# A change to a kernel

A Trainium2 kernel in raw Bass. Each change is traced through the code before it is run; then its result is given, and at the end why.

## The inputs

From the reference program:

~~~python
D_MODEL = 1024
BATCH = 1
SEQ = 512
DEPTH = 2
CHUNK = 64
N_MIXERS = 2
N_A = (DEPTH + 1) // 2
N_B = DEPTH // 2
D_RNN = D_MODEL
RG_BLOCKS = 4
RG_BW = D_RNN // RG_BLOCKS
CONV_W = 4
RG_C = 8.0
SB_HEADS = 16
SB_HEAD_DIM = D_MODEL // SB_HEADS
Q_BLOCK = 128
D_FF = int(math.ceil(8 * D_MODEL / 3 / 256) * 256)
RMS_EPS = 1e-6
DEPTH_2 = 1
GRID_W = 64
HEAD_DIM = 64
NA_HEADS = 8
NA_KH_MAX = 8
NA_KW = 16
NA_QBLK = 16
NA_BAND = 2 * NA_KW
NA_W = NA_HEADS * HEAD_DIM
GQA_HEADS = 8
GQA_KV_HEADS = 2
GQA_QBLK = 128
ROPE_THETA = 10000.0
GQA_Q_W = GQA_HEADS * HEAD_DIM
GQA_KV_W = GQA_KV_HEADS * HEAD_DIM
MEM_TOKENS = 256
MEM_HEADS = 4
MEM_HEAD_DIM = 128
MEM_W = MEM_HEADS * MEM_HEAD_DIM
N_BRANCH = 3
BRANCH_WIDTH = 512
GATE_W = N_BRANCH * D_MODEL
IN_W = 3 * NA_W + GQA_Q_W + 2 * GQA_KV_W + MEM_W + GATE_W
N_EXPERTS = 16
EC_CAPACITY_FACTOR = 2
D_FF_EXPERT = 1024
LN_EPS = 1e-5
DN_ALPHA = (2 * DEPTH_2) ** 0.25
DN_BETA = (8 * DEPTH_2) ** -0.25
NEG_INF = -1e30
def setup_inputs(seed=0):
    out = dict(first_inputs(seed))
    for name, value in second_inputs(seed + 1).items():
        if name != "x":
            out[name + "_2"] = value
    return out
def setup_inputs(seed=0):
    import zlib
    import numpy as np
    out = dict(_drawn_inputs(seed))
    spreads = {}
    factors = {'norm_mix_g': 2.92,
     'a_b_r': 8.0,
     'a_b_i': 8.0,
     'b_gate_2': 8.0,
     'na_rpb_2': 29.273,
     'gqa_q_gain_2': 8.0,
     'gqa_k_gain_2': 8.0,
     'ln2_b_2': 2.75}
    for name, (base, spread) in spreads.items():
        noise = np.random.default_rng([zlib.crc32(name.encode()), seed]).standard_normal(out[name].shape)
        drawn = base * np.exp(spread * noise) if base else spread * noise
        out[name] = __import__('jax').numpy.asarray(drawn.astype(out[name].dtype))
    for name, factor in factors.items():
        out[name] = (out[name] * factor).astype(out[name].dtype)
    return out
~~~

## The kernel

This version passes the check below. Parts that the changes do not touch are left out, as marked.

~~~python
import math
from collections import namedtuple
from contextlib import ExitStack
import numpy as np
import concourse.bass as bass
from concourse import mybir
F = mybir.dt.float32
R = mybir.dt.float32r
B16 = mybir.dt.bfloat16
ALU = mybir.AluOpType
ACT = mybir.ActivationFunctionType
AX = mybir.AxisListType
T = 512
D = 1024
DC = 8
FF = 2816
FH = 11
# ... lines 18 to 20 left out
NRAW = 6
# ... lines 22 to 27 stand in the diff
NRING = 16
# ... lines 29 to 40 left out
NVEC = _at
# ... lines 42 to 48 left out
NORMS = (("gmix", 0), ("gffn", 0), ("gmix", 8), ("gffn", 8), ("gfin", 0))
# ... lines 50 to 52 left out
class Signal:
    def __init__(self, sem, known, step=1):
        self.sem, self.known, self.step, self.n, self.at = sem, known, step, 0, {}
    def did(self, *event):
        self.n += self.step
        self.at[event] = self.n
        return self.sem, self.step
    def also(self, *event):
        self.at[event] = self.n
    def __call__(self, *event):
        return self.sem, self.known[event] if self.known is not None else 1
Group = namedtuple("Group", "units total n rhs fresh k0")
Part = namedtuple("Part", "u first tiles ends")
class Order:
    def __init__(self):
# ... lines 68 to 74 stand in the diff
        b = self.free.pop(0)
        self.bank[key], self.before[key] = b, self.freed.get(b)
    def release(self, key, signal, *event):
        b = self.bank[key]
        assert b not in self.free
        self.freed[b] = (signal, event)
        self.free.append(b)
    def only(self, *which):
        self.free = list(which)
    def unit(self, name, idx, tiles):
        self.units.append((name, idx, tiles))
        return len(self.units) - 1
    def group(self, key, units, rhs, fresh=False, n=T, k0=0):
        parts = [u if isinstance(u, Part) else Part(self.unit(*u), 0, u[2], True) for u in units]
        self.groups[key] = Group(parts, sum(p.tiles for p in parts), n, rhs, fresh, k0)
        self.claim(*key)
    def tiles(self, key, k0, k1):
        g, k = self.groups[key], 0
# ... lines 93 to 100 stand in the diff
        self.group(key, units, rhs, fresh, n, k0)
        self.tiles(key, 0, self.groups[key].total)
    def lin_steps(self, key, units, rhs, done, fresh=False, n=T, size=4):
        self.group(key, units, rhs, fresh, n)
        total = self.groups[key].total
        for k in range(0, total, size):
            self.tiles(key, k, min(k + size, total))
            if k + size >= total:
                done()
# ... lines 110 to 115 stand in the diff
            next(gen, None)
def finish(gen):
    for _ in gen:
        pass
def rglru_order(o):
    def x(c):
        o.lin(("x", c), [("win", (8 + c,), 8)], "h")
    def x_scaled(c):
        o.add("x_scaled", c)
        o.release(("x", c), "scaled", "x", c)
# ... lines 126 to 132 stand in the diff
        o.add("gates", n, u)
# ... lines 134 to 148 left out
    def out(c, last):
# ... lines 150 to 157 stand in the diff
    halves = [("win", (8, slice(None), slice(4 * i, 4 * i + 4)), 4) for i in range(2)]
    o.group(("x", 0), halves, "h", True)
# ... lines 160 to 272 left out
    o.release(("rs", n), "root", "rs", n)
# ... lines 274 to 301 stand in the diff
            for i in range(3):
# ... lines 303 to 356 left out
        o.freed[b] = ("soft", ("t", DC - 1, b // 3))
    o.only(0, 1, 2, 3, 4, 5, 6, 7)
# ... lines 359 to 377 stand in the diff
            halves()
            o.tiles(key, 1, 8)
        else:
            key = ("out", 1, c, "last")
            o.lin(key, [Part(u, c % 4 // 2, 1, c % 4 == 2)], "o", fresh=c == 0, k0=DC - 1)
# ... lines 383 to 390 stand in the diff
    o.claim("mask2")
# ... lines 392 to 403 left out
        o.bank[key], o.before[key] = b, obank[b]
# ... lines 405 to 410 left out
    def gate(g, d, size=4):
# ... lines 412 to 416 left out
    def branch(g, d, size=4):
# ... lines 418 to 423 left out
    def branches(g, size=4):
# ... lines 425 to 438 left out
        units = [(g, u) for g in groups for u in range(g["n"])]
# ... lines 440 to 460 left out
    def rope(name, tile, size=4):
# ... lines 462 to 489 left out
    for h in range(4):
# ... lines 491 to 496 left out
        o.release(("mk", h), "scaled", "mk", h)
    for t in range(2):
# ... lines 499 to 505 stand in the diff
# ... lines 506 to 636 left out
        o.freed[b] = obank[b]
# ... lines 638 to 646 left out
# ... lines 647 to 653 stand in the diff
def experts_order(o, us):
# ... lines 655 to 781 left out
        for half in range(2):
# ... lines 783 to 855 left out
    for half in range(2):
        for c in range(0, DC, 2):
            o.add("out", half, c)
def whole_order():
# ... lines 860 to 864 left out
# ... lines 865 to 870 stand in the diff
    S = {}
    with ExitStack() as ctx:
        def sb(name, shape, dt=F, cx=None):
            return (cx or ctx).enter_context(nc.sbuf_tensor(name, shape, dt))
        def signal(name, step=1):
            S[name] = Signal(ctx.enter_context(nc.semaphore("s_" + name)), plan[name] if plan is not None else None, step)
            return S[name]
        PS = ctx.enter_context(nc.psum_tensor("PS", [128, 8, 512], F))
        X = sb("X", [128, DC, T])
# ... lines 880 to 885 left out
        SM = sb("SM", [128, 16])
# ... lines 887 to 889 left out
        RS = sb("RS", [128, T], F, dense)
# ... lines 891 to 893 left out
        HH = sb("HH", [128, DC, T], R, dense)
        HL = sb("HL", [128, DC, T], R, dense)
        RAW = [sb(f"RAW{i}", [128, 1024], F, dense) for i in range(NLATE)]
# ... lines 897 to 900 left out
        WH = [sb(f"WH{i}", [128, 1024], R, dense) for i in range(NSPL)]
        WL = [sb(f"WL{i}", [128, 1024], R, dense) for i in range(NSPL)]
        GX = sb("GX", [128, 2, T], F, dense)
        ph = ExitStack()
# ... lines 905 to 917 left out
        WM = sb("WM", [128, T], R, pa)
        pa.close()
# ... lines 920 to 925 stand in the diff
            ML[l] = sb(f"ML{l}", [128, FH, T], R, ph)
# ... lines 927 to 932 stand in the diff
        OL = sb("OL", [128, DC, T], R, ph)
        QK = [sb(f"QK{i}", [128, 3, T], F, ph) for i in range(2)]
# ... lines 935 to 939 left out
        ph = ExitStack()
        YP = [sb(f"YP{i}", [128, 2, 4, T], R, ph) for i in range(2)]
        ACC = sb("ACC", [128, DC, T], F, ph)
# ... lines 943 to 957 left out
        PG = [sb(f"PG{i}", [128, T], F, pg) for i in range(4)]
# ... lines 959 to 961 left out
        NV, BI = [None] * 2, [None] * 2
# ... lines 963 to 973 left out
        GH = sb("GH", [128, DC, T], R, ph)
        GL = sb("GL", [128, DC, T], R, ph)
# ... lines 976 to 996 left out
        PE = sb("PE", [128, 4, 256], R, px)
        HG = [sb("HG", [128, 512], F, px)[:, :], C[:, CST["ones"] + 2048:CST["ones"] + 2560]]
        HT = [t.rearrange("p (c n) -> p c n", n=128) for t in HG]
        late = [sb(f"SL{i}", [128, 2048], F, px) for i in (15, 10, 11)]
# ... lines 1001 to 1010 left out
        SL = early + late + once + x_slots
# ... lines 1012 to 1014 left out
        SD = sb("SD", [128, 3, 4], F, px)
# ... lines 1016 to 1020 left out
        d_raw = [signal(f"d_raw{i}", 16) for i in range(NRAW)]
# ... lines 1022 to 1025 left out
        lin, red, att, tr, ex = (signal(n) for n in ("lin", "red", "att", "tr", "ex"))
        whs, hi, sq, root, gate, soft, prob, turn, silu, yout, xnat, lnx = (signal(n) for n in (
            "whs", "hi", "sq", "root", "gate", "soft", "prob", "turn", "silu", "yout", "xnat", "lnx"))
        wlo, summed, lo, rsv, scaled, conv, xup, turned, stick, smax, masked, gated, roped, route, xs, mul, ln = (
# ... lines 1030 to 1035 stand in the diff
            return C[:, CST[n] + a:CST[n] + a + w]
# ... lines 1037 to 1044 left out
        RQ = {f"q{c}": AF[:, 8 * (c % 2):8 * (c % 2) + 8] for c in range(4)}
        ROPE = {"k": (KS[:, 0, :], KS[:, 1, :])}
        for c in range(4):
            ROPE[f"q{c}"] = YP[1][:, 0, c, :], YP[1][:, 1, c, :]
# ... lines 1049 to 1056 stand in the diff
            return PS[:, o.bank[key], :]
# ... lines 1058 to 1065 left out
        def freed(*key):
            name, event = o.before[key]
            return S[name](*event)
# ... lines 1069 to 1083 left out
        where.update((i, j) for j, i in enumerate(ring))
        issue = ring[:NEARLY] + [SPARE[0][0]] + ring[NEARLY:NEARLY + 2] + [SPARE[1][0], SPARE[2][0]] + ring[NEARLY + 2:]
        turns = [where[i] for i in range(len(SL))]
        for i in range(len(SL), len(loads)):
            while i > spare.get(turns[0], i):
                turns.pop(0)
            where[i] = turns.pop(0)
            turns.append(where[i])
# ... lines 1092 to 1104 stand in the diff
                    src = src.rearrange("c p n -> p c n")
                elif by_k or name == "wout" and isinstance(idx[0], slice):
                    src = src.rearrange("c p a n -> p c a n")
# ... lines 1108 to 1114 stand in the diff
                    e.wait_ge(*lin(*o.last(("br", 0, DC - 1))))
                elif n == 7:
                    e.wait_ge(*lo("g", DC - 1))
# ... lines 1118 to 1142 left out
                else:
                    dst = SL[j][:, :].rearrange("p (e f n) -> p e f n", e=2, f=2)
# ... lines 1145 to 1152 left out
        def pool_program(e):
# ... lines 1154 to 1156 left out
                e.memset(XB[i][:, 0:4], 0.0).then_inc(*pool.did("pad", i))
# ... lines 1158 to 1163 stand in the diff
                    e.tensor_tensor(RI[p][:, 1, :], RI[p][:, 1, :], XC[2 * (n % 2) + p][:, :], ALU.mult).then_inc(
# ... lines 1165 to 1203 left out
                elif kind == "x_turn":
                    tb, = a
                    e.wait_ge(*tr("xt", tb, 1))
                    e.wait_ge(*hi("xh", tb))
                    e.tensor_tensor(XL[:, tb, :], XF[:, tb, :], XH[:, tb, :].bitcast(F), ALU.subtract).then_inc(
                        *xnl.did(tb))
                elif kind == "branch" and a[0] == 1:
# ... lines 1211 to 1220 stand in the diff
                e.wait_ge(*sa(n, c - 1))
                e.tensor_tensor(SA[:, :], SA[:, :], SQ[:, c % 2, :], ALU.add).then_inc(*sa.did(n, c))
        def x_ready(e, n, c):
            if n == 0:
                e.wait_ge(*d_x[c]())
            else:
# ... lines 1227 to 1237 stand in the diff
            e.wait_ge(*smax("m", *key))
            e.activation(P, Sc, ACT.Exp, bias=SM[:, 4 * k + 1:4 * k + 2], scale=scale,
                         accum_out=SM[:, 4 * k + 2:4 * k + 3]).then_inc(*prob.did(*key))
        def act_turn(e, key, dst, n):
            e.wait_ge(*tr(*key))
            e.activation(dst, bank(*key)[:, 0:128 * n].rearrange("p (j q) -> p j q", j=n), ACT.Copy).then_inc(
                *turn.did(*key))
        def act_program(e):
            for c in range(DC):
                e.dma_start(X[:, c, :], I["x"][:, c, :]).then_inc(*d_x[c].did())
            for kind, *a in o.steps:
# ... lines 1249 to 1252 left out
                elif kind == "high":
                    n, c = a
                    name, i = NORMS[n]
# ... lines 1256 to 1266 stand in the diff
                    for c in range(DC):
                        e.activation(S0[:, c, :], X[:, c, :], ACT.Square).then_inc(*sq.did(0, c))
                    e.activation(SM[:, 0:1], vec("eps", 0), ACT.Sqrt).then_inc(*gate.did("lam", 3))
# ... lines 1270 to 1323 left out
                elif kind == "gelu":
                    n, = a
                    for p in range(2):
                        e.wait_ge(*scaled("gt", 2 * n + p))
                        e.activation(GG[p][:, :], GG[p][:, :], ACT.Gelu_apprx_tanh).then_inc(*gate.did("gelu", n, p))
                elif kind == "scan_out":
                    n, *ps = a
                    for p in ps or range(2):
                        e.wait_ge(*conv("y", n, p))
# ... lines 1333 to 1340 stand in the diff
                elif kind == "scores":
                    c, _ = a
# ... lines 1343 to 1539 left out
                elif kind == "out" and a[1] % 4 == 0:
                    half, c = a
                    e.wait_ge(*tr("ot", half, c))
                    for y in range(2):
                        e.activation(X[:, c + y, 256 * half:256 * half + 256], bank("ot", half, c)[:, 256 * y:256 * y + 256],
                                     ACT.Identity, bias=vec("l2b", c + y), scale=vec("l2g", c + y)).then_inc(
                            *lnx.did("out", half, c + y))
                    if half and c == 4:
                        for z in (0, 4):
                            e.wait_ge(*lnx("out", 1, z + 1))
                            e.dma_start(OUT[z:z + 2, :, 256:512].rearrange("c p n -> p c n"), X[:, z:z + 2, 256:512]).then_inc(
# ... lines 1551 to 1559 stand in the diff
        def dve_scaled(e, dst, src, done, event, m=1.0, r=None):
            r = RS[:, 0:T] if r is None else r
            e.wait_ge(*lin(*done))
            if m == 1.0:
                e.tensor_tensor(dst, src, r, ALU.mult).then_inc(*scaled.did(*event))
            else:
                e.scalar_tensor_tensor(out=dst, in0=src, scalar=m, in1=r, op0=ALU.mult, op1=ALU.mult).then_inc(
                    *scaled.did(*event))
# ... lines 1568 to 1580 left out
        def dve_program(e):
            for kind, *a in o.steps:
# ... lines 1583 to 1586 left out
# ... lines 1587 to 1596 stand in the diff
# ... lines 1597 to 1665 left out
                elif kind == "add_x":
# ... lines 1667 to 1669 left out
                    e.wait_ge(*lin(*o.last(key)))
                    if m == 1.0:
                        e.tensor_tensor(X[:, c, :], X[:, c, :], bank(*key), ALU.add).then_inc(*xup.did(*key))
                    else:
                        e.scalar_tensor_tensor(out=X[:, c, :], in0=bank(*key), scalar=m, in1=X[:, c, :], op0=ALU.mult,
# ... lines 1675 to 1687 stand in the diff
# ... lines 1688 to 1955 left out
                    e.tensor_reduce(m4, lg, AX.X, ALU.add).then_inc(*route.did("sum"))
# ... lines 1957 to 1994 left out
                    e.tensor_tensor(PQ[:, :], bank("pos")[:, 0:128], CH[:, :].bitcast(F), ALU.mult).then_inc(
                        *route.did("pq"))
# ... lines 1997 to 2058 left out
                elif kind == "out" and a[1] % 4:
                    half, c = a
                    e.wait_ge(*tr("ot", half, c))
                    for y in range(2):
                        e.tensor_scalar(X[:, c + y, 256 * half:256 * half + 256], bank("ot", half, c)[:, 256 * y:256 * y + 256],
                                        vec("l2g", c + y), vec("l2b", c + y), ALU.mult, ALU.add).then_inc(
                            *ln.did("out", half, c + y))
        def pe_tiles(e, key, k0, k1):
# ... lines 2067 to 2073 stand in the diff
                            e.wait_ge(*wlo("u", u))
                        if k == 0 and o.before[key]:
                            e.wait_ge(*freed(*key))
                        xh, xl = pe_operand(e, g, key, g.k0 + k)
# ... lines 2078 to 2081 left out
                        if t == nt - 1 and ends:
                            m.then_inc(*lin.did("u", u))
                            if k == g.total - 1:
                                lin.also("g", *key)
# ... lines 2086 to 2091 stand in the diff
                    e.wait_ge(*lo("h", {"x": 0, "g": 1 + 2 * key[1], "qkv": 2, "qm": 4}[key[0]], k))
                return HH[:, k, :], HL[:, k, :]
            if g.rhs == "y":
                if g.fresh:
                    e.wait_ge(*lo("y", k))
# ... lines 2097 to 2122 left out
        def pe_program(e):
# ... lines 2124 to 2129 stand in the diff
                        m = e.matmul(bank("warm0"), WM[:, 0:128], WM[:, :], start=True, stop=True)
# ... lines 2131 to 2141 left out
                        *red.did("rs", n))
# ... lines 2143 to 2149 stand in the diff
                            if o.before["ri", n, p, w]:
# ... lines 2151 to 2219 left out
                elif kind == "natural":
# ... lines 2221 to 2225 left out
                    else:
                        _, c, j = key
                        e.wait_ge(*scaled("nv", c))
                        pe_turn(e, key, [NB[:, cb, 128 * hf:128 * hf + 128] for cb in (2 * j, 2 * j + 1) for hf in range(2)])
                elif kind == "mv":
# ... lines 2231 to 2237 stand in the diff
                            mh, ml = (M[:, k, 128 * t:128 * t + 128] for M in (MMH, MML))
# ... lines 2239 to 2345 left out
                elif kind == "residual":
                    for tb in range(4):
                        for h in range(2):
                            if o.before["mix", tb, h]:
                                e.wait_ge(*freed("mix", tb, h))
                            for c in range(4):
                                if tb == 0:
                                    e.wait_ge(*xup("final", 4 * h + c))
                                e.matmul(bank("mix", tb, h)[:, 128 * c:128 * c + 128], rows(tb, h)[:, c, :], ident,
# ... lines 2355 to 2361 stand in the diff
                    for tb in tbs:
                        xh, xl = (G[:, k, 128 * tb:128 * tb + 128] for G in (GH, GL))
# ... lines 2364 to 2614 left out
    half = 32
# ... lines 2616 to 2623 left out
        st = np.clip(col - 8, 0, 48)
# ... lines 2625 to 2635 left out
    vec = np.zeros((128, NVEC), np.float32)
# ... lines 2637 to 2676 left out
        "wg": np.stack([_tiles(w) for w in f["ffn_w_gate"]]),
        "wu": np.stack([_tiles(w) for w in f["ffn_w_up"]]),
        "wd": np.stack([np.stack([_tiles(w[:1408]), _tiles(w[1408:])]) for w in wd]),
        "wqkv": _tiles(f["b_w_qkv"][0]),
        "wbo": _tiles(f["b_w_out"][0]),
# ... lines 2682 to 2705 left out
~~~

## The check

Each version is built for the chip and then run in the instruction-level simulator with its race detector on. The run must end, and the outputs must be finite and agree with the reference within bounds. A version can fail by a data race, a semaphore race, a deadlock, NaN or inf, wrong values, a read of memory that it has not written, or a refusal by the build. The simulator fills memory that was never written with NaN and refuses most reads of bytes that still belong to an earlier tile. The race detector takes semaphore waits and drains, with what follows from them, as order. Queue order serves between TensorE's matmuls and transposes, except in the row-tile case below; on another engine it does not order a compute instruction's write after an earlier compute instruction's read, whatever the distance. It also counts as data races, when nothing orders them, two engines on one PSUM bank and 32-partition quadrant, reads included; two matmuls from different row tiles of one tiling mode into one bank and quadrant; and two Pool instructions in which different Q7 cores both read or both write the same 16 partitions, the cores being counted from each operand's start partition. A wait on an engine's compute instruction covers its earlier compute instructions. Most reads of SBUF or PSUM bytes last written under another tensor's name are refused, padding included.

## Change 1, to the kernel above

~~~diff
--- before.py
+++ after.py
@@ -22,6 +22,8 @@
 NLATE = 4
 NSPL = 3
 AHEAD = 2
+HALVES = 2 * NSPL
+W11, T1, T3, W22, W21, T2, T4 = range(7)
 NE = 16
 CAP = 64
 NEARLY = 10
@@ -68,7 +70,7 @@
         self.steps, self.units, self.groups = [], [], {}
         self.bank, self.before = {}, {}
         self.free, self.freed = list(range(8)), {}
-        self.rounded, self.parted = set(), set()
+        self.rounded, self.parted, self.first_unit = set(), set(), {}
     def add(self, *step):
         self.steps.append(step)
     def claim(self, *key):
@@ -93,8 +95,8 @@
         for p in g.units:
             a, b = max(k, k0), min(k + p.tiles, k1)
             if a < b:
-                if a == k and p.first == 0 and p.u + AHEAD not in self.parted:
-                    self.add("split_low" if p.u + AHEAD in self.rounded else "split", p.u + AHEAD)
+                if a == k and p.first == 0:
+                    self.add("ahead", p.u)
                 self.add("mm", key, a, b)
             k += p.tiles
     def lin(self, key, units, rhs, fresh=False, n=T, k0=0):
@@ -110,6 +112,39 @@
             yield
     def last(self, key):
         return "g", *key
+    def size(self, u):
+        return 1 if self.units[u][0] == "st" else 2
+    def settle(self):
+        self.pos, p = [], 0
+        for u in range(len(self.units)):
+            p += p % self.size(u)
+            self.pos.append(p)
+            p += self.size(u)
+        steps, self.steps, v = self.steps, [], AHEAD
+        for s in steps:
+            if s[0] != "ahead":
+                self.steps.append(s)
+                continue
+            while v < len(self.units) and self.pos[v] + self.size(v) <= self.pos[s[1]] + HALVES:
+                self.split(v)
+                v += 1
+    def split(self, u):
+        name, idx, _ = self.units[u]
+        if name != "st":
+            if u not in self.parted:
+                self.add("split_low" if u in self.rounded else "split", u)
+            return
+        l, i, j = idx
+        if i % FH == 0 and j == W11:
+            self.add("sum", l, i, T1)
+            self.add("sum", l, i, T3)
+        self.add("split", u)
+        if j == T1:
+            self.add("sum", l, i, T2)
+        elif j == W21:
+            self.add("sum", l, i, T4)
+        elif j in (T2, T4) and (i + 1) % FH:
+            self.add("sum", l, i + 1, T1 if j == T2 else T3)
 def step(gen, n=1):
     for _ in range(n):
         if gen is not None:
@@ -126,7 +161,7 @@
     def gates(n):
         u = len(o.units)
         o.units.append(("wri", (n,), 8))
-        o.add("split", u + AHEAD)
+        o.add("ahead", u)
         for p in range(2):
             for w in range(2):
                 o.claim("ri", n, p, w)
@@ -150,8 +185,7 @@
         key = ("out", 0, c, "last") if last else ("out", 0, c)
         add_x(o, key, c)
         if last or c > 3:
-            o.add("high", 1, c)
-            o.add("low", 1, c)
+            normal(o, 1, c)
     o.claim("warm0")
     o.add("warm0")
     o.release(("warm0",), "red", "warm0")
@@ -274,28 +308,63 @@
 def add_x(o, key, c, mul=1.0):
     o.add("add_x", key, c, mul)
     o.release(key, "xup", *key)
+def normal(o, n, c):
+    o.add("high", n, c)
+    if n in (1, 3):
+        o.add("differ" if c < 4 else "combine", n, c % 4)
+    o.add("low", n, c)
+    if n in (1, 3) and c > 3:
+        o.add("combine_low", n, c % 4)
 def ffn_order(o, layer, norm):
+    def outputs(i):
+        o.add("outputs", layer, i)
+        for b in "cba":
+            o.release((b, layer, i), "scaled", b, layer, i)
     for half in range(2):
         for f in range(FH):
             i = half * FH + f
-            o.lin(("g", layer, i), [("wg", (layer, i), 8)], "h", fresh=i == 0)
-            o.group(("u", layer, i), [("wu", (layer, i), 8)], "h")
-            k = 6 if layer else 4
-            o.tiles(("u", layer, i), 0, k)
+            u = [o.unit("st", (layer, i, j), 4) for j in range(7)][0]
+            o.first_unit[layer, i] = u
+            three = sorted(o.free[:2]) + o.free[2:3]
+            for b, n in zip("abc", three):
+                o.free.remove(n)
+                o.bank[b, layer, i], o.before[b, layer, i] = n, o.freed.get(n)
+            def product(j, k0=0, k1=4):
+                if k0 == 0:
+                    o.add("ahead", u + j)
+                o.add("product", layer, i, j, k0, k1)
+            product(W11)
             if i == 0:
+                product(T1, 0, 3)
+                o.add("first", layer, i)
+                product(T3, 0, 3)
+                product(W21, 0, 3)
+                for j in (T1, T3, W21):
+                    product(j, 3, 4)
+                product(W22)
+                product(T2)
                 rest(o, norm - 1)
-            o.tiles(("u", layer, i), k, 8)
-            o.add("swiglu", layer, half, f)
-            o.release(("g", layer, i), "scaled", "g", layer, i)
-            o.release(("u", layer, i), "scaled", "u", layer, i)
+            else:
+                if f:
+                    outputs(i - 1)
+                product(T1)
+                o.add("first", layer, i)
+                product(T3)
+                if f:
+                    o.add("swiglu", layer, half, f - 1)
+                product(W22)
+                product(W21)
+                product(T2)
+            product(T4)
+        outputs(i)
+        o.add("swiglu", layer, half, f)
         for c in range(DC):
             key = ("d", layer, half, c)
             o.lin(key, [("wd", (layer, half, c, slice(None), slice(0, 6)), 6),
                         ("wd", (layer, half, c, slice(None), slice(6, 11)), 5)], ("m", layer, half), fresh=c == 0)
             add_x(o, key, c)
             if half == 1:
-                o.add("high", norm, c)
-                o.add("low", norm, c)
+                normal(o, norm, c)
 def sb_order(o):
     def project():
         for c in range(DC):
@@ -359,19 +428,13 @@
     added = []
     def halves():
         while added:
-            c = added.pop(0)
-            o.add("high", 3, c)
-            o.add("low", 3, c)
+            normal(o, 3, added.pop(0))
     for c in range(DC):
         key = ("out", 1, c)
         if c % 4 == 0:
             u = o.unit("wbo", (slice(c, c + 3, 2), slice(None), DC - 1), 2)
         if c == DC - 1:
-            o.group(key, [("wbo", (c,), 8)], "o")
-            u = len(o.units) - 1 + AHEAD
-            o.parted.add(u)
-            o.add("split_high", u)
-            o.tiles(key, 0, 8)
+            o.lin(key, [("wbo", (c,), 8)], "o")
         elif c % 2:
             o.group(key, [("wbo", (c,), 8)], "o")
             o.tiles(key, 0, 1)
@@ -383,8 +446,6 @@
         add_x(o, key, c)
         added.append(c)
     halves()
-    o.add("split_low", u)
-    o.awaited = u
 def mixer2_order(o):
     o.late = len(o.units)
     o.claim("mask")
@@ -499,7 +560,7 @@
         o.claim("mv", t)
     for j in range(4):
         u = o.unit("wmkv", (slice(4, 8), slice(None), slice(2 * j, 2 * j + 2)), 8)
-        o.add("split", u + AHEAD)
+        o.add("ahead", u)
         o.add("mv", j, u)
         if j > 1:
             step(kg, 1)
@@ -647,7 +708,7 @@
     us = []
     for k in range(DC):
         us.append(o.unit("w2o", (slice(None), slice(None), k), 8))
-        o.add("split", us[k] + AHEAD)
+        o.add("ahead", us[k])
         if k < 5:
             o.add("mix", k, us[k], range(4), (0, 1))
     return us
@@ -865,6 +926,7 @@
     us = mixer2_order(o)
     o.n_dense = len(o.units)
     experts_order(o, us)
+    o.settle()
     return o
 def program(nc, I, OUT, plan, stop=None):
     o = whole_order()
@@ -920,6 +982,7 @@
         TA = [sb(f"TA{i}", [128, 3, T], F, ph) for i in range(2)]
         ph.close()
         MH, ML, G1, S1, U1 = [None] * 2, [None] * 2, [None] * 2, [None] * 2, [None] * 2
+        SH, SO = [None] * 2, [None] * 2
         for l in range(2):
             ph = ExitStack()
             MH[l] = sb(f"MH{l}", [128, FH, T], R, ph)
@@ -927,6 +990,8 @@
             G1[l] = sb(f"G1{l}", [128, 2, T], F, ph)
             S1[l] = sb(f"S1{l}", [128, 2, T], F, ph)
             U1[l] = sb(f"U1{l}", [128, 2, T], F, ph)
+            SH[l] = sb(f"SH{l}", [128, 4, 3, 256], R, ph)
+            SO[l] = sb(f"SO{l}", [128, 4, 3, 256], R, ph)
             ph.close()
         ph = ExitStack()
         OH = sb("OH", [128, DC, T], R, ph)
@@ -1030,6 +1095,7 @@
             signal(n) for n in ("wlo", "summed", "lo", "rsv", "scaled", "conv", "xup", "turned", "stick", "smax",
                                 "masked", "gated", "roped", "route", "xs", "mul", "ln"))
         sa, pool, acc, xnl, back = (signal(n) for n in ("sa", "pool", "acc", "xnl", "back"))
+        wsum, differ, comb, kept = (signal(n) for n in ("wsum", "differ", "comb", "kept"))
         def vec(n, i=0):
             return V[:, VEC[n] + i:VEC[n] + i + 1]
         def cst(n, a=0, w=128):
@@ -1049,8 +1115,28 @@
         BEFORE = {"q0": "k", "q1": "q0", "q2": "q1", "q3": "q2"}
         NT = [t[:, :].rearrange("p (j n) -> p j n", n=128) for t in (ST, SA)]
         units, nu = o.units, len(o.units)
-        raw_of = [u % NRAW if u < o.late else (u - o.late) % NLATE for u in range(nu)]
-        user = [max((v for v in range(u) if raw_of[v] == raw_of[u]), default=None) for u in range(nu)]
+        fetch, fetch_of = [], {}
+        for u, (name, idx, nt) in enumerate(units):
+            if u == o.late:
+                late_fetch = len(fetch)
+            if name != "st":
+                fetch_of[u] = len(fetch)
+                fetch.append((u, name, idx, nt, u))
+            elif idx[2] == W11:
+                l, i, _ = idx
+                fetch_of["g", l, i], fetch_of["u", l, i] = len(fetch), len(fetch) + 1
+                fetch.append((("g", l, i), "wg", (l, i), 8, u + T4))
+                fetch.append((("u", l, i), "wu", (l, i), 8, u + T2))
+        raw_of = {f[0]: n % NRAW if n < late_fetch else (n - late_fetch) % NLATE for n, f in enumerate(fetch)}
+        before_in, last_by = [], {}
+        for f in fetch:
+            before_in.append(last_by.get(raw_of[f[0]]))
+            last_by[raw_of[f[0]]] = f[4]
+        held, holder = [], {}
+        for u in range(nu):
+            mine = [(o.pos[u] + x) % HALVES for x in range(o.size(u))]
+            held.append(sorted({holder[h] for h in mine if h in holder}))
+            holder.update((h, u) for h in mine)
         def rows(tb, h):
             return X[:, 4 * h:4 * h + 4, 128 * tb:128 * tb + 128]
         def bank(*key):
@@ -1092,13 +1178,23 @@
             issue.append(i)
         def slot(i):
             return where[i]
+        def split_slot(W, u):
+            h = o.pos[u] % HALVES
+            return W[h // 2][:, 512 * (h % 2):512 * (h % 2) + 512 * o.size(u)]
+        def weights(l, i, which):
+            g, up = (RAW[raw_of[m, l, i]] for m in "gu")
+            return {W11: g[:, 0:512], T2: g[:, 0:512], W21: g[:, 512:1024], T4: g[:, 512:1024], W22: up[:, 512:1024],
+                    T3: up[:, 0:512], T1: GX[:, i % 2, :]}[which]
+        def unscaled(u):
+            name, idx, nt = units[u]
+            return weights(*idx) if name == "st" else RAW[raw_of[u]][:, 0:nt * 128]
         def sp_program(e):
             e.dma_start(V[:, :], I["vec"]).then_inc(*d_vec.did())
-            for u, (name, idx, nt) in enumerate(units):
-                if u == 2:
+            for n, (u, name, idx, nt, _) in enumerate(fetch):
+                if n == 2:
                     e.wait_ge(*d_x[2]())
-                if user[u] is not None:
-                    e.wait_ge(*wlo("u", user[u]))
+                if before_in[n] is not None:
+                    e.wait_ge(*wlo("u", before_in[n]))
                 src = I[name][idx]
                 by_k = name == "wmkv" and len(idx) == 3
                 if name in ("wbo", "w2o") and len(idx) == 3 and isinstance(idx[2], int):
@@ -1108,7 +1204,7 @@
                 dst = RAW[raw_of[u]][:, 0:nt * 128]
                 dst = (dst.rearrange("p (c a b) -> p c a b", c=4, a=2) if by_k or name == "wout" and isinstance(idx[0], slice)
                        else dst.rearrange("p (a b) -> p a b", a=nt))
-                e.dma_start(dst, src).then_inc(*d_raw[raw_of[u]].did(u))
+                e.dma_start(dst, src).then_inc(*d_raw[raw_of[u]].did(*(u if isinstance(u, tuple) else (u,))))
             for n, i in enumerate(issue):
                 j, src = slot(i), loads[i]
                 if n == 0:
@@ -1158,6 +1254,20 @@
             for kind, *a in o.steps:
                 if kind == "high" and a[0]:
                     pool_norm(e, *a)
+                elif kind == "differ":
+                    n, m = a
+                    x_ready(e, n, m)
+                    e.tensor_tensor(S1[n // 2][:, m // 2, 256 * (m % 2):256 * (m % 2) + 256], X[:, m, 256:512], X[:, m, 0:256],
+                                    ALU.subtract).then_inc(*differ.did(n, m))
+                elif kind == "sum":
+                    pool_sum(e, *a)
+                elif kind == "outputs":
+                    l, i = a
+                    G, U = G1[l][:, i % 2, 256:512], U1[l][:, i % 2, :]
+                    e.wait_ge(*scaled("c", l, i))
+                    e.tensor_tensor(G, G, RS[:, 256:512], ALU.mult).then_inc(*pool.did("fg", l, i))
+                    e.wait_ge(*scaled("b", l, i))
+                    e.tensor_tensor(U, U, RS[:, :], ALU.mult).then_inc(*pool.did("fu", l, i))
                 elif kind == "sigmoid" and a[2] == 1:
                     n, p, _ = a
                     e.wait_ge(*gate("ri", n, p, 1))
@@ -1211,10 +1321,27 @@
                     _, d = a
                     e.wait_ge(*gated("br", 1, d))
                     e.tensor_tensor(ACC[:, d, :], ACC[:, d, :], GX[:, d % 2, :], ALU.add).then_inc(*acc.did(1, d))
+        def pool_sum(e, l, i, which):
+            u, W = o.first_unit[l, i], [weights(l, i, w) for w in range(7)]
+            if which == T1:
+                e.wait_ge(*d_raw[raw_of["g", l, i]]("g", l, i))
+                e.wait_ge(*d_raw[raw_of["u", l, i]]("u", l, i))
+                before = (l, i - 2) if i > 1 else (l - 1, 2 * FH + i - 2)
+                if before in o.first_unit:
+                    e.wait_ge(*wlo("u", o.first_unit[before] + T1))
+                e.tensor_tensor(W[T1], W[W11], RAW[raw_of["u", l, i]][:, 0:512], ALU.add).then_inc(*wsum.did(l, i, T1))
+            elif which == T3:
+                e.tensor_tensor(W[T3], RAW[raw_of["u", l, i]][:, 0:512], W[W22], ALU.add).then_inc(*wsum.did(l, i, T3))
+            elif which == T2:
+                e.wait_ge(*wlo("u", u + W11))
+                e.wait_ge(*wsum(l, i, T3))
+                e.tensor_tensor(W[T2], W[T3], W[W11], ALU.add).then_inc(*wsum.did(l, i, T2))
+            else:
+                e.wait_ge(*wlo("u", u + W21))
+                e.wait_ge(*wsum(l, i, T2))
+                e.tensor_tensor(W[T4], W[T2], W[W21], ALU.add).then_inc(*wsum.did(l, i, T4))
         def pool_norm(e, n, c):
             e.wait_ge(*sq(n, c))
-            if (n, c) == (3, 5):
-                e.wait_ge(*wlo("u", o.awaited))
             if c == 0:
                 e.tensor_copy(SA[:, :], SQ[:, 0, :]).then_inc(*sa.did(n, 0))
             else:
@@ -1227,11 +1354,18 @@
                 e.wait_ge(*xup(*((None, ("out", 0, c) if c > 3 else ("out", 0, c, "last"), ("d", 0, 1, c), ("out", 1, c) if c % 2 else ("out", 1, c, "last"),
                                   ("d", 1, 1, c))[n])))
         def act_split(e, u):
-            n = units[u][2] * 128
-            e.wait_ge(*d_raw[raw_of[u]](u))
-            if u >= NSPL:
-                e.wait_ge(*lin("u", u - NSPL))
-            e.activation(WH[u % NSPL][:, 0:n], RAW[raw_of[u]][:, 0:n], ACT.Copy).then_inc(*whs.did("u", u))
+            name, idx, nt = units[u]
+            n = nt * 128
+            if name != "st":
+                e.wait_ge(*d_raw[raw_of[u]](u))
+            elif idx[2] in (W11, W21, W22):
+                m = ("u" if idx[2] == W22 else "g", *idx[:2])
+                e.wait_ge(*d_raw[raw_of[m]](*m))
+            else:
+                e.wait_ge(*wsum(*idx))
+            for v in held[u]:
+                e.wait_ge(*lin("u", v))
+            e.activation(split_slot(WH, u)[:, 0:n], unscaled(u), ACT.Copy).then_inc(*whs.did("u", u))
         def act_softmax(e, key, P, Sc, k, scale, free):
             if free is not None:
                 e.wait_ge(*free)
@@ -1256,11 +1390,29 @@
                     x_ready(e, n, c)
                     if n + c == 0:
                         e.wait_ge(*d_vec())
-                    e.activation(HH[:, c, :], X[:, c, :], ACT.Copy, scale=vec(name, i + c)).then_inc(*hi.did("h", n, c))
+                    w = slice(0, 256 if n in (1, 3) and c < 4 else T)
+                    e.activation(HH[:, c, w], X[:, c, w], ACT.Copy, scale=vec(name, i + c)).then_inc(*hi.did("h", n, c))
                     if n:
                         if c >= 2:
                             e.wait_ge(*sa(n, c - 2))
                         e.activation(SQ[:, c % 2, :], X[:, c, :], ACT.Square).then_inc(*sq.did(n, c))
+                elif kind == "combine":
+                    n, m = a
+                    l, (name, i) = n // 2, NORMS[n]
+                    e.wait_ge(*differ(n, m))
+                    e.activation(SH[l][:, m, 2, :], S1[l][:, m // 2, 256 * (m % 2):256 * (m % 2) + 256], ACT.Copy,
+                                 scale=vec(name, i + m)).then_inc(*hi.did("s3", n, m))
+                    e.wait_ge(*comb("n2", n, m))
+                    e.activation(SH[l][:, m, 0:2, :].rearrange("p a n -> p (a n)"), G1[l][:, m % 2, :], ACT.Copy).then_inc(
+                        *hi.did("n52", n, m))
+                    e.wait_ge(*comb("n3", n, m))
+                    e.activation(HH[:, m, 256:512], U1[l][:, m % 2, 0:256], ACT.Copy).then_inc(*hi.did("n3", n, m))
+                elif kind == "first":
+                    l, i = a
+                    if i == 0:
+                        e.wait_ge(*lo("s", 1 + 2 * l, 3))
+                    e.wait_ge(*lin("u", o.first_unit[l, i] + W11))
+                    e.activation(S1[l][:, i % 2, 0:256], bank("a", l, i)[:, 0:256], ACT.Copy).then_inc(*kept.did(l, i))
                 elif kind == "squares":
                     e.dma_start(C[:, :], I["cst"]).then_inc(*d_cst.did("c"))
                     e.dma_start(WRT[:, :, :], I["wrt"]).then_inc(*d_cst.did())
@@ -1333,8 +1485,10 @@
                         e.activation(YH[:, 2 * n + p, :], TA[p][:, 1, :], ACT.Copy).then_inc(*hi.did("y", 2 * n + p))
                 elif kind == "swiglu":
                     l, half, f = a
-                    z, i = f % 2, half * FH + f
-                    e.wait_ge(*scaled("g", l, i))
+                    i = half * FH + f
+                    z = i % 2
+                    e.wait_ge(*scaled("a", l, i))
+                    e.wait_ge(*pool("fg", l, i))
                     e.activation(S1[l][:, z, :], G1[l][:, z, :], ACT.Silu).then_inc(*silu.did("f", l, i))
                     e.wait_ge(*mul("f", l, i))
                     e.activation(MH[l][:, f, :], U1[l][:, z, :], ACT.Copy).then_inc(*hi.did("m", l, half, f))
@@ -1551,9 +1705,9 @@
                                 *d_end.did(1, z))
         def dve_split(e, u):
             n = units[u][2] * 128
-            wh, wl, raw = WH[u % NSPL][:, 0:n], WL[u % NSPL][:, 0:n], RAW[raw_of[u]][:, 0:n]
+            wh, wl = (split_slot(W, u)[:, 0:n] for W in (WH, WL))
             e.wait_ge(*whs("u", u))
-            e.tensor_tensor(wl, raw, wh.bitcast(F), ALU.subtract).then_inc(*wlo.did("u", u))
+            e.tensor_tensor(wl, unscaled(u), wh.bitcast(F), ALU.subtract).then_inc(*wlo.did("u", u))
         def dve_low(e, dst, src, high, *event):
             e.wait_ge(*hi(*event))
             e.tensor_tensor(dst, src, high.bitcast(F), ALU.subtract).then_inc(*lo.did(*event))
@@ -1587,10 +1741,42 @@
                 elif kind == "low":
                     n, c = a
                     name, i = NORMS[n]
+                    w = slice(0, 256 if n in (1, 3) and c < 4 else T)
                     e.wait_ge(*hi("h", n, c))
-                    e.scalar_tensor_tensor(out=HL[:, c, :], in0=X[:, c, :], scalar=vec(name, i + c),
-                                           in1=HH[:, c, :].bitcast(F), op0=ALU.mult, op1=ALU.subtract).then_inc(
+                    e.scalar_tensor_tensor(out=HL[:, c, w], in0=X[:, c, w], scalar=vec(name, i + c),
+                                           in1=HH[:, c, w].bitcast(F), op0=ALU.mult, op1=ALU.subtract).then_inc(
                         *lo.did("h", n, c))
+                elif kind == "combine":
+                    n, m = a
+                    c, l, (name, i) = m + 4, n // 2, NORMS[n]
+                    gm, gc = vec(name, i + m), vec(name, i + c)
+                    n5, n2 = G1[l][:, m % 2, 0:256], G1[l][:, m % 2, 256:512]
+                    n3, x22 = U1[l][:, m % 2, 0:256], U1[l][:, m % 2, 256:512]
+                    x_ready(e, n, c)
+                    e.tensor_scalar(x22, X[:, c, 256:512], gc, None, ALU.mult).then_inc(*comb.did("x22", n, m))
+                    e.wait_ge(*comb("x22", n, m))
+                    e.scalar_tensor_tensor(out=n5, in0=X[:, m, 256:512], scalar=gm, in1=x22, op0=ALU.mult,
+                                           op1=ALU.subtract).then_inc(*comb.did("n5", n, m))
+                    e.wait_ge(*comb("n5", n, m))
+                    e.scalar_tensor_tensor(out=n2, in0=X[:, m, 0:256], scalar=gm, in1=n5, op0=ALU.mult,
+                                           op1=ALU.subtract).then_inc(*comb.did("n2", n, m))
+                    e.wait_ge(*comb("n2", n, m))
+                    e.scalar_tensor_tensor(out=n3, in0=X[:, c, 0:256], scalar=gc, in1=n2, op0=ALU.mult,
+                                           op1=ALU.subtract).then_inc(*comb.did("n3", n, m))
+                elif kind == "combine_low":
+                    n, m = a
+                    l, (name, i) = n // 2, NORMS[n]
+                    e.wait_ge(*hi("s3", n, m))
+                    e.scalar_tensor_tensor(out=SO[l][:, m, 2, :], in0=S1[l][:, m // 2, 256 * (m % 2):256 * (m % 2) + 256],
+                                           scalar=vec(name, i + m), in1=SH[l][:, m, 2, :].bitcast(F), op0=ALU.mult,
+                                           op1=ALU.subtract).then_inc(*comb.did("s3", n, m))
+                    e.wait_ge(*hi("n52", n, m))
+                    e.tensor_tensor(SO[l][:, m, 0:2, :].rearrange("p a n -> p (a n)"), G1[l][:, m % 2, :],
+                                    SH[l][:, m, 0:2, :].rearrange("p a n -> p (a n)").bitcast(F), ALU.subtract).then_inc(
+                        *comb.did("n52", n, m))
+                    e.wait_ge(*hi("n3", n, m))
+                    e.tensor_tensor(HL[:, m, 256:512], U1[l][:, m % 2, 0:256], HH[:, m, 256:512].bitcast(F),
+                                    ALU.subtract).then_inc(*lo.did("s", n, m))
                 elif kind == "squares":
                     for c in range(1, DC):
                         e.wait_ge(*sq(0, c))
@@ -1675,13 +1861,31 @@
                                                op1=ALU.add).then_inc(*xup.did(*key))
                 elif kind == "swiglu":
                     l, half, f = a
-                    z, i = f % 2, half * FH + f
-                    dve_scaled(e, G1[l][:, z, :], bank("g", l, i), o.last(("g", l, i)), ("g", l, i))
-                    dve_scaled(e, U1[l][:, z, :], bank("u", l, i), o.last(("u", l, i)), ("u", l, i))
-                    e.wait_ge(*scaled("u", l, i))
+                    i = half * FH + f
+                    z = i % 2
+                    e.wait_ge(*pool("fu", l, i))
                     e.wait_ge(*silu("f", l, i))
                     e.tensor_tensor(U1[l][:, z, :], U1[l][:, z, :], S1[l][:, z, :], ALU.mult).then_inc(*mul.did("f", l, i))
                     dve_low(e, ML[l][:, f, :], U1[l][:, z, :], MH[l][:, f, :], "m", l, half, f)
+                elif kind == "outputs":
+                    l, i = a
+                    G, U, P = (t[l][:, i % 2, :] for t in (G1, U1, S1))
+                    a_, b_, c_ = (o.bank[b, l, i] for b in "abc")
+                    two = "p (y n) -> p y n"
+                    e.wait_ge(*kept(l, i))
+                    e.wait_ge(*lin("u", o.first_unit[l, i] + T4))
+                    e.tensor_tensor(U[:, 0:256], PS[:, c_, 0:256], P[:, 0:256], ALU.subtract).then_inc(*comb.did("v", l, i))
+                    e.wait_ge(*comb("v", l, i))
+                    e.tensor_tensor(P.rearrange(two, y=2), PS[:, b_, :].rearrange(two, y=2),
+                                    U[:, 0:256].unsqueeze(1).to_broadcast([128, 2, 256]), ALU.add).then_inc(
+                        *comb.did("yz", l, i))
+                    e.wait_ge(*comb("yz", l, i))
+                    e.tensor_tensor(G[:, 256:512], PS[:, c_, 256:512], P[:, 256:512], ALU.subtract).then_inc(
+                        *scaled.did("c", l, i))
+                    e.tensor_tensor(U.rearrange(two, y=2), PS[:, a_:b_ + 1:b_ - a_, 256:512],
+                                    P[:, 0:256].unsqueeze(1).to_broadcast([128, 2, 256]), ALU.add).then_inc(
+                        *scaled.did("b", l, i))
+                    e.tensor_tensor(G[:, 0:256], PS[:, a_, 0:256], RS[:, 0:256], ALU.mult).then_inc(*scaled.did("a", l, i))
                 elif kind == "sb_consts":
                     e.tensor_copy(IB[:, 0:128], ident).then_inc(*stick.did("ident"))
                     e.tensor_copy(IB[:, 128:256], cst("nmask")).then_inc(*stick.did("consts"))
@@ -2067,7 +2271,7 @@
             g, k = o.groups[key], 0
             out = bank(*key)[:, 0:g.n]
             for u, first, nt, ends in g.units:
-                wh, wl = WH[u % NSPL], WL[u % NSPL]
+                wh, wl = split_slot(WH, u), split_slot(WL, u)
                 for t in range(nt):
                     if k0 <= k < k1:
                         if t == 0:
@@ -2086,6 +2290,32 @@
                         elif k == g.total - 1:
                             m.then_inc(*lin.did("g", *key))
                     k += 1
+        def pe_product(e, l, i, j, k0, k1):
+            n, u = 1 + 2 * l, o.first_unit[l, i] + j
+            b, x = {W11: ("a", 0), W21: ("a", 0), W22: ("a", 1), T1: ("b", 0), T3: ("b", 1), T2: ("c", 0), T4: ("c", 1)}[j]
+            out = bank(b, l, i)[:, 256 * x:256 * x + 256]
+            wh, wl = split_slot(WH, u), split_slot(WL, u)
+            if k0 == 0:
+                e.wait_ge(*wlo("u", u))
+                if j == W21:
+                    e.wait_ge(*kept(l, i))
+                elif j in (W11, T1, T2) and o.before[b, l, i]:
+                    e.wait_ge(*freed(b, l, i))
+            for k in range(k0, k1):
+                if i == 0:
+                    e.wait_ge(*(lo("h", n, k) if j == W11 else lo("h", n, 4 + k) if j in (W21, T4) else lo("s", n, k)))
+                if j in (T1, T2, T3):
+                    s = {T1: 0, T2: 1, T3: 2}[j]
+                    xh, xl = SH[l][:, k, s, :], SO[l][:, k, s, :]
+                else:
+                    c, t = {W11: (k, 0), W22: (k, 256), W21: (4 + k, 0), T4: (4 + k, 256)}[j]
+                    xh, xl = HH[:, c, t:t + 256], HL[:, c, t:t + 256]
+                w = slice(128 * k, 128 * k + 128)
+                e.matmul(out, wh[:, w], xh, start=j in (W11, T1, T2) and k == 0, stop=False, skip_group_check=True)
+                e.matmul(out, wh[:, w], xl, start=False, stop=False, skip_group_check=True)
+                m = e.matmul(out, wl[:, w], xh, start=False, stop=k == 3, skip_group_check=True)
+                if k == 3:
+                    m.then_inc(*lin.did("u", u))
         def pe_operand(e, g, key, k):
             if g.rhs == "h":
                 if g.fresh:
@@ -2124,6 +2354,8 @@
             for kind, *a in o.steps:
                 if kind == "mm":
                     pe_tiles(e, *a)
+                elif kind == "product":
+                    pe_product(e, *a)
                 elif kind == "warm0":
                     e.wait_ge(*pool("warm"))
                     for i in range(NWARM):
@@ -2143,7 +2375,7 @@
                 elif kind == "gates":
                     n, u = a
                     e.wait_ge(*wlo("u", u))
-                    wh, wl = WH[u % NSPL], WL[u % NSPL]
+                    wh, wl = split_slot(WH, u), split_slot(WL, u)
                     for p in range(2):
                         for w in range(2):
                             out = bank("ri", n, p, w)
@@ -2231,7 +2463,7 @@
                     j, u = a
                     e.wait_ge(*wlo("u", u))
                     for k in (2 * j, 2 * j + 1):
-                        wh, wl = (W[u % NSPL][:, :].rearrange("p (c a b) -> p a c b", c=4, a=2)[:, k % 2] for W in (WH, WL))
+                        wh, wl = (split_slot(W, u).rearrange("p (c a b) -> p a c b", c=4, a=2)[:, k % 2] for W in (WH, WL))
                         for t in range(2):
                             if k == 0 and o.before["mv", t]:
                                 e.wait_ge(*freed("mv", t))
@@ -2355,7 +2587,7 @@
                                          start=c == 0, stop=False, is_transpose=True, skip_group_check=True)
                 elif kind == "mix":
                     k, u, tbs, halves = a
-                    wh, wl = WH[u % NSPL], WL[u % NSPL]
+                    wh, wl = split_slot(WH, u), split_slot(WL, u)
                     if tbs[0] == 0:
                         e.wait_ge(*wlo("u", u))
                         e.wait_ge(*lo("g", k))
~~~

### Trace

1. Hunks in order.
- Constants: `HALVES = 6`, and unit names `W11, T1, T3, W22, W21, T2, T4` = 0 to 6.
- `Order`: `first_unit`, "ahead" steps in place of "split", and `settle`/`split`, which place the splits and the Pool "sum" steps.
- `normal` replaces the high/low pairs. `ffn_order` now uses seven products into three banks a, b, c.
- `sb_order`: the special `parted`/`awaited` handling goes. The mixer steps use "ahead".
- SBUF: `SH`, `SO`, each [128, 4, 3, 256] fp32r, per layer.
- Semaphores: `wsum`, `differ`, `comb`, `kept`.
- SP: a `fetch` list separate from the units. `WH`/`WL` become six half slots.
- Pool: `differ`, `sum`, `outputs`. The `awaited` wait goes.
- ACT: split waits by `held`, "combine", "first", and a changed swiglu wait.
- DVE: "combine", "combine_low", "outputs".
- PE: `pe_product`. Gates, mv and mix use `split_slot`.

2. Slots of the splits. An "st" unit has size 1 and others size 2, with an even start for size 2. A split v is placed at "ahead" of u while `self.pos[v] + self.size(v) <= self.pos[s[1]] + HALVES`. Inside a run of st units with first unit u, "ahead" of W11 admits v up to u+5, and "ahead" of T1 up to u+6. Slot pos % 6 of unit u+6 was last held by u, and `for v in held[u]: e.wait_ge(*lin("u", v))` covers that reuse. `wlo` follows `whs`, so the WL slot is covered as well. The slot arithmetic closes.

3. Can ACT stall on the first trip (i = 0)? "Ahead" of W21 (u+4) places splits up to u+9, and u+9 needs lin of u+3, which is W22. PE reaches W22 after the k = 3 parts of T1, T3 and W21. Those need `lo("s", n, 3)` and `kept`. The combine steps and "first" stand earlier in the step list than that split, so ACT has passed them. No cycle appears here. In the later order T2 needs wlo of W11 and T4 needs wlo of W21, both split earlier.

4. Algebra. W11 goes to a[0:256] and is copied to S1 by "first". Then W21 adds to a[0:256], giving the gate's first half. W22 adds into a[256:512]; T1 and T3 go to b, T2 and T4 to c. Start flags: W11, T1 and T2 have `start=... and k == 0`, and the other products use start False: W22, T3 and T4 on disjoint columns, whose bits that start cleared, and W21 on W11's columns, to which it adds. For i > 0 the issue order is W11, T1, T3, W22, W21, T2, T4. In each bank the starting product comes first, so accumulation is sound.

5. Is the bank-a copy apart from TensorE's writes? The read is `e.wait_ge(*lin("u", o.first_unit[l, i] + W11))`, then `e.activation(S1[l][:, i % 2, 0:256], bank("a", l, i)[:, 0:256], ACT.Copy).then_inc(*kept.did(l, i))`. The writers of bank a after W11 are W22 and W21. In `pe_product` only `if j == W21: e.wait_ge(*kept(l, i))` waits on the copy.

6. For i = 0 W21's wait precedes W22 in PE order (`product(j, 3, 4)` for W21, then `product(W22)`). W21's first part, `product(W21, 0, 3)`, is the k0 == 0 call and holds the wait. That trip closes.

7. For i = 1 the steps are product W11, outputs(0), product T1, first, product T3, swiglu unless f is 0, product W22, product W21. W22 therefore enters bank a before the `kept` wait. Its only wait is `e.wait_ge(*wlo("u", u))` with u = first_unit + 3.

Could that wait carry order from the copy? wlo(u+3) follows whs(u+3) on ACT, and that split was placed by an "ahead" of a unit no later than W11 (which already admits u+5). On ACT it stands before "first" of the same i. DVE's subtraction for u+3 likewise stands at that earlier place, and `kept(l, i)` is first waited for by DVE in outputs(i), later still. The wait on T3's wlo (u+2) is earlier yet. At i > 0 the `lo` waits are skipped, and `freed` is waited for only for W11, T1 and T2. T1's own `freed` wait concerns an earlier i's banks.

8. So PE can run W11, T1, T3 and W22 with no order against ACT's copy. W22 writes a[256:512] on partitions 0-127 while ACT may read a[0:256] on the same partitions: same 2 KiB bank, same quadrants, different columns. The Trainium skill's PSUM page says disjoint columns of one bank and quadrant still collide, and that guarding is by bank and quadrant. The check counts two engines on one bank and quadrant as a data race, reads included. The pattern recurs on every i other than 0 of each layer.

9. Pool sums. T1 reads `RAW[raw_of["u", l, i]][:, 0:512]` and writes GX. T3 writes `W[T3]`, which is `up[:, 0:512]`, the same bytes. The T3 branch holds no wait at all. At i % FH == 0 `split` adds sum T1 and sum T3 back to back, so nothing waits on `wsum(l, i, T1)` between them.

10. Does the Pool queue order that write after the read? Each core would work on its own 16 partitions in sequence, but the check says queue order outside TensorE does not order a write after an earlier read. The write is therefore a second unordered pair, present from layer 0's first i. By contrast T2 has `e.wait_ge(*wsum(l, i, T3))` and T4 has `e.wait_ge(*wsum(l, i, T2))`, each covering the earlier Pool reads.

11. DVE "outputs": `v` reads P[0:256] and `yz` rewrites P after `comb("v")`. U is rewritten after `comb("yz")`. Each DVE instruction reads one PSUM operand, and `PS[:, a_:b_ + 1:b_ - a_, 256:512]` needs a below b, given by `sorted(o.free[:2])`. The bank a reads come after T4's lin, later than every product of that i. These close.

12. The space for SH and SO (24 KiB per layer) cannot be totalled, since many allocations are left out. The aliasing of late RAW slots and GX is also partly unseen. Neither carries the verdict.

13. Ranking: the T1/T3 write after read on Pool is met first, in layer 0's first sums. The W22 write beside ACT's read of bank a follows at i = 1 and does not depend on the Pool rule. Both lack an ordering wait on any schedule, and no build refusal, cycle or wrong formula showed itself. The forecast is a data race.

Verdict before the run: it fails with a data race (chance of passing: 4 in 100).

### Result

The version failed with a data race.

~~~text
PsumBankConflict: PSUM bank conflict (core 0): Activation READ(PS) and the earlier PE WRITE(PS) both use PSUM bank 1, partitions 0-31, and nothing orders them: the earlier instruction is PE instruction #827 and engine Activation is only synchronized with PE instructions through #791.
Prior Instruction I-9854 :  PE Matmult out=[dt.float32@PS_set+768:[[4096, 128], [1, 256]]] in=[dt.float32r@HH_set+1792:[[4096, 128], [1, 256]], dt.float32r@WL2_set+384:[[1024, 128], [1, 128]]] start_tensor_calc=False stop_tensor_calc=True tile_size=(128, 128) tile_position=(0, 0)  update:S[s_lin]++1
Current Instruction I-2404 : ACT Activation wait:S[s_lin]>=53 out=[dt.float32@S10_set+512:[[1024, 128], [1, 256]]] in=[dt.float32@PS_set+512:[[4096, 128], [1, 256]], 0, 1, 0] func=ActivationFunctionType.Copy  update:S[s_kept]++1
~~~

## Trying a fix

Steps 7 and 8 found it. PE #827 ends W22: `PS_set+768` is bank 1, column 256; `HH_set+1792` is chunk 3. The 36 matmuls after #791, W11's last, are T1, T3 and W22. ACT's `s_kept` copy races. W22 needs W21's wait; step 9's T3 sum needs one too.

~~~diff
--- before.py
+++ after.py
@@ -1332,4 +1332,5 @@
                 e.tensor_tensor(W[T1], W[W11], RAW[raw_of["u", l, i]][:, 0:512], ALU.add).then_inc(*wsum.did(l, i, T1))
             elif which == T3:
+                e.wait_ge(*wsum(l, i, T1))
                 e.tensor_tensor(W[T3], RAW[raw_of["u", l, i]][:, 0:512], W[W22], ALU.add).then_inc(*wsum.did(l, i, T3))
             elif which == T2:
@@ -2298,5 +2299,5 @@
             if k0 == 0:
                 e.wait_ge(*wlo("u", u))
-                if j == W21:
+                if j in (W22, W21):
                     e.wait_ge(*kept(l, i))
                 elif j in (W11, T1, T2) and o.before[b, l, i]:
~~~

W22 now enters bank a only after `kept`. The copy stands behind splits that need at most W11's `lin`, so PE's wait closes no cycle; at i = 0 it repeats W21's. The T3 sum waits for an earlier Pool instruction, which cannot block. No space or semaphore is added. The remaining risk is a fault hidden later, in layer 1's aliasing of `S1`, `SH` and `SO`, or in left-out users of `GX`. Chance of passing: 77 in 100.

The patched version passed the check.

The pass bears out step 7's pair: W22 now waits for `kept`. It does not prove the T3 hunk, which no run tested alone. "step 9's T3 sum needs one too" rests on the check's words about queue order alone, and no run supports it: the failing run got past the i = 0 sums and named another pair. The patch cures the reported fault, adds a wait on Pool that the message did not call for, and gives up W22's overlap with ACT's copy. The patched version was not run on a chip.

## Why change 1 failed

The deciding rule is in the check and on the Trainium skill's PSUM page: two engines must not meet in one bank and quadrant, even at disjoint columns. Before the change the gate and up products had a bank each, and each was read only after its group's last matmul, through `o.last(("g", l, i))` and `o.last(("u", l, i))`. A chip is exposed too: the page reports `PSUM_COLLISION` and mostly wrong reads if the accesses overlap. Whether they overlap in time here was not run.

The trace in hindsight. The forecast of a data race was right. Steps 7 and 8 decided it.

Step 13's "is met first" is false: the run stopped at the PSUM pair of an odd i, after the first T1 and T3 sums. Step 10's "The write is therefore a second unordered pair" was not borne out either, as no message names the sums. No printed line says why the check accepts them. The Trainium skill calls GPSIMD strict FIFO per Q7, and both sums use the same partitions. The patched version adds a wait there, so its pass does not show that one was needed.

Step 7's "T1's own `freed` wait concerns an earlier i's banks" does not fit i = 1, whose banks are claimed before `outputs(0)` releases those of i = 0. That wait can only concern an older user of the bank, and the step's conclusion stands.

Step 12 left the space open. The patched version, with the same `SH` and `SO`, settles that.

To carry over. When a change splits one PSUM bank between products and another engine reads one part mid-accumulation, check that every later TensorE write to that bank in the quadrants read, other columns included, is ordered after the read, by its own wait or by one that TensorE has passed before it.
